# Two transformer layers with four attention mixers and a squared-ReLU MLP

A Trainium2 kernel in Tile, and a series of changes to it. Each change is traced through the code, then its result is given.

For each layer `attention` runs four mixers and their gates from one planned stream. `add_rows` then adds the `out` projection to the rows `X`, `norm` makes the transposed operand, and `up` and `add_product` compute the MLP in four blocks of 1024 hidden columns. In `mm3` and `add_product` each fp32 operand comes split into `hi` and `lo`, and three matmuls stand for one product. `add_product` takes seven products of half-size operands per block; `left_sums` and `right_sums` yield their operands while the next block's `up` is traced (the last block's after the last `up`), and VectorE adds the results into `X`. Weights arrive by DMA, ScalarE and VectorE split them, and TensorE accumulates in PSUM. Tiles of one tag share a fixed number of slots, and a slot is released only after every access to its tile.

## The inputs

The reference program's inputs, by name, type and shape:

~~~text
x: float32 [1, 512, 1024]
attn_norm_g: float32 [2, 1024]
w_in: float32 [2, 1024, 7552]
a_qk_norm_g: float32 [2, 2, 64]
a_sink: float32 [2, 8]
b_qk_norm_g: float32 [2, 2, 64]
c_qk_norm_g: float32 [2, 2, 32]
c_lambda: float32 [2, 4, 32]
c_subln_g: float32 [2, 64]
d_qk_norm_g: float32 [2, 2, 64]
d_rel_bias: float32 [2, 4, 15, 31]
w_branch_a: float32 [2, 512, 1024]
w_branch_b: float32 [2, 128, 1024]
w_branch_c: float32 [2, 256, 1024]
w_branch_d: float32 [2, 256, 1024]
w_out: float32 [2, 1024, 1024]
mlp_norm_g: float32 [2, 1024]
w_up: float32 [2, 1024, 4096]
w_down: float32 [2, 4096, 1024]
~~~

## The kernel

This version passes the check below. Parts that the changes do not touch are left out, as marked.

~~~python
import math
from contextlib import ExitStack
import numpy as np
import concourse.bass as bass
import concourse.tile as tile
from concourse import mybir
from concourse.masks import make_identity
F32 = mybir.dt.float32
F32R = mybir.dt.float32r
I32 = mybir.dt.int32
AF = mybir.ActivationFunctionType
ALU = mybir.AluOpType
AX = mybir.AxisListType
PSUM = bass.MemoryType.PSUM
DRAM = bass.MemoryType.DRAM
P = 128
S = 512
NT = S // P
D = 1024
KD = D // P
DEPTH = 2
MLP = 4096
EPS = 1e-6
BIG = 1e30
TOP = 3.0e38
RSQRT_MAGIC = float(0x5F3759DF)
A_Q, A_K, A_V = 0, 512, 640
B_Q, B_K, B_V = 768, 1152, 1536
C_Q, C_K, C_V = 1920, 2176, 2432
D_Q, D_K, D_V = 2688, 2944, 3200
GATES = 3456
class Weights:
    def __init__(self):
        self.units = []
        self.size = 0
    def add(self, layer, name, k0, kk, segs):
        n = sum(w for _, w in segs)
        off = self.size
        self.units.append((off, layer, name, k0, kk, tuple(segs), n))
        self.size += P * kk * n
        return off, n
    def pack(self, mats):
        flat = np.empty(self.size, np.float32)
        for off, layer, name, k0, kk, segs, n in self.units:
            rows = mats[name][layer][k0 * P:(k0 + kk) * P].reshape(kk, P, -1)
            dst = flat[off:off + P * kk * n].reshape(P, kk, n)
            c = 0
            for s, w in segs:
                dst[:, :, c:c + w] = rows[:, :, s:s + w].transpose(1, 0, 2)
                c += w
        return flat
TOTAL_W = DEPTH * (D * 7552 + (512 + 128 + 256 + 256) * D + D * D + 2 * D * MLP)
NSTACK, NV, NPROB, NPT, NYS = 6, 3, 9, 5, 13
NQK = 4
CHAIN = 9.0
NPOOL = 5
NQS = 2
EVAC = 'act'
NLO, NHI, NRAW = 4, 4, 3
NLEFT, NRIGHT, NSPLIT = 3, 6, 2
BACKLOG = 1.0
STREAM = "D0 gD1 D1 A0 A1 gD2 zD2 gD0 zD0 zD1 B0 B1 B2 gA0 zA0 gA2 C0 zA2 gA1 zA1 C1 gB1 zB1 gC1 gB2 gB0 zB0 zB2 gC0 zC1 zC0 gC2 zC2"
class Job:
    def __init__(self, left):
        self.left = left
class Pair:
    def __init__(self, scored, done):
        self.turn, self.left, self.scored, self.done = 0, 2, scored, done
class Plan:
    def __init__(self):
        self.t = {"pe": 0.0, "dve": 0.0, "act": 0.0, "pool": 0.0}
        self.tasks = []
        self.free = {}
    def use(self, engine, us):
        self.t[engine] = max(self.t[engine], self.t["pe"]) + us
    def take(self, what, n=1):
        self.free[what] -= n
        assert self.free[what] >= 0, what
    def give(self, what, n=1):
        self.free[what] += n
    def has(self, what, n=1):
        return lambda: self.free[what] >= n
    def add(self, priority, gen):
        self.tasks.append([priority, len(self.tasks), gen, 0.0])
        self.tasks.sort(key=lambda x: (x[0], x[1]))
    def run(self):
        while self.tasks:
            best, wake = None, None
            for x in self.tasks:
                if callable(x[3]):
                    if x[3]():
                        best = x
                        break
                elif x[3] <= self.t["pe"]:
                    best = x
                    break
                else:
                    wake = x[3] if wake is None else min(wake, x[3])
            if best is None:
                assert wake is not None, "the plan cannot go on"
                self.t["pe"] = wake
                continue
            try:
                got = next(best[2])
            except StopIteration:
                self.tasks.remove(best)
                continue
            if callable(got):
                best[3] = got
            else:
                late = max(0.0, max(self.t["dve"], self.t["act"]) - self.t["pe"])
                best[3] = self.t["pe"] + BACKLOG * late + got if got else 0.0
def size(ap):
    n = 1
    for d in ap.shape[1:]:
        n *= d
    return n
def lambda_init(layer):
    return 0.8 - 0.6 * math.exp(-0.3 * layer)
class Net:
    def __init__(self, ctx, tc, ins, out, depth=DEPTH):
# ... lines 122 to 126 left out
        pool = lambda name, bufs, **kw: ctx.enter_context(tc.tile_pool(name=name, bufs=bufs, **kw))
# ... lines 128 to 134 left out
    def setup(self):
        nc, c, I = self.nc, self.const, self.ins
        self.ident = c.tile([P, P], F32, name="ident")
        make_identity(nc, self.ident)
        self.ident_r = c.tile([P, P], F32R, name="ident_r")
        nc.vector.tensor_copy(self.ident_r, self.ident)
        self.rope64n = c.tile([P, 2, NT, 32], F32, name="rope64n")
        self.rope32n = c.tile([P, 2, NT, 16], F32, name="rope32n")
        nc.sync.dma_start(self.rope64n, I["rope64n"])
        nc.sync.dma_start(self.rope32n, I["rope32n"])
        self.blk = c.tile([P, 2], F32, name="blk")
# ... lines 146 to 148 left out
    def balanced_copy(self, out, in_):
        self.turn ^= 1
        if self.turn:
            self.nc.scalar.copy(out, in_)
        else:
            self.nc.vector.tensor_copy(out, in_)
    def act(self, n):
        self.plan.use("act", 0.06 + n / 1230)
    def dve(self, n, fast=False):
        self.plan.use("dve", 0.07 + n / (1920 if fast else 960))
    def pe(self, n):
        self.plan.t["pe"] += n / 2400
    def split(self, hi, lo, src):
        self.nc.scalar.copy(hi, src)
        self.nc.vector.tensor_tensor(lo, src, hi.bitcast(F32), op=ALU.subtract)
        self.act(size(src))
        self.dve(size(src))
    def transpose(self, out, in_):
        short = in_.dtype == F32R
        self.nc.tensor.transpose(out, in_, self.ident_r if short else self.ident)
        self.pe(128 if short else 256)
    def rsqrt(self, pool, ss, n, scale, tag, eng=None):
        nc = self.nc
        eng = eng or nc.gpsimd
        y = pool.tile([P, n], F32, name=f"rs_y_{tag}", tag=f"rs_y_{tag}")
        v = pool.tile([P, n], F32, name=f"rs_v_{tag}", tag=f"rs_v_{tag}")
        w = pool.tile([P, n], F32, name=f"rs_w_{tag}", tag=f"rs_w_{tag}")
# ... lines 176 to 183 left out
    def unit(self, layer, name, k0, kk, segs):
        nc = self.nc
        off, n = self.W.add(layer, name, k0, kk, segs)
        raw = self.wp.tile([P, kk, n], F32, name="w_raw", tag="w_raw", bufs=NRAW)
        hi = self.wp.tile([P, kk, n], F32R, name="w_hi", tag="w_hi", bufs=NHI)
        lo = self.wp.tile([P, kk, n], F32R, name="w_lo", tag="w_lo", bufs=NLO)
# ... lines 190 to 195 left out
        return hi, lo
    def chunk(self, layer, name, k0, kt, segs, order=None):
        n = sum(w for _, w in segs)
        kk = max(1, min(kt, 768 // n))
        while kt % kk:
            kk -= 1
        got = []
        starts = range(0, kt, kk)
        if order:
            starts = sorted(starts, key=lambda k: max(order.index(k + j) for j in range(kk)))
        for k in starts:
            hi, lo = self.unit(layer, name, k0 + k, kk, segs)
            got += [(k + j, hi[:, j, :], lo[:, j, :]) for j in range(kk)]
        return got
    @staticmethod
    def col_chunks(start, total):
        c, left = start, total
        while left:
            w = 384 if left >= 384 else left
            yield c, w
            c += w
            left -= w
    def mm3(self, ps, st, mv, first, last):
        nc = self.nc
        nc.tensor.matmul(ps, st[0], mv[0], start=first, stop=False)
        nc.tensor.matmul(ps, st[0], mv[1], start=False, stop=False)
        nc.tensor.matmul(ps, st[1], mv[0], start=False, stop=last)
        self.pe(3 * size(mv[0]))
    def tm_steps(self, ps, act, toks, units):
        for i, (k, hi, lo) in enumerate(units):
            self.mm3(ps, (act[0][:, k, toks], act[1][:, k, toks]), (hi, lo), i == 0, i == len(units) - 1)
            if i % 2:
                yield 0
    def fm_steps(self, ps, act, units, c0, toks=slice(0, S)):
        for i, (k, hi, lo) in enumerate(units):
            self.mm3(ps, (hi[:, c0:c0 + P], lo[:, c0:c0 + P]), (act[0][:, k, toks], act[1][:, k, toks]),
                     i == 0, i == len(units) - 1)
            if i % 2:
                yield 0
    def tm_group(self, *args):
        for _ in self.tm_steps(*args):
            pass
    def fm_group(self, *args):
        for _ in self.fm_steps(*args):
            pass
    def squares(self, pool, x, ms):
        junk = pool.tile([P, x.shape[1]], F32, name="norm_sq", tag="norm_sq", bufs=1)
        self.nc.scalar.activation(junk, x, AF.Square, scale=D ** -0.5, accum_out=ms)
    def load_gain(self, pool, gain):
        g = pool.tile([P, D], F32, name="norm_g", tag="norm_g", bufs=1)
        self.nc.sync.dma_start(g, gain.partition_broadcast(P))
        return g
    def norm(self, pool, X, ms, g):
        nc = self.nc
        hi = self.hp.tile([P, KD, S], F32R, name="h_hi", tag="h_hi")
        lo = self.hp.tile([P, KD, S], F32R, name="h_lo", tag="h_lo")
        stt = nc.vector.scalar_tensor_tensor
        for t in range(NT):
            small = lambda name: pool.tile([P, 1], F32, name=name, tag=name, bufs=4)
            v, vh, y, w = small("norm_v"), small("norm_vh"), small("norm_y"), small("norm_w")
            nc.vector.tensor_scalar(v, ms[t][0], EPS, None, op0=ALU.add)
            for part in ms[t][1:]:
                nc.vector.tensor_tensor(v, v, part, op=ALU.add)
            nc.vector.tensor_scalar(y.bitcast(I32), v.bitcast(I32), -0.5, RSQRT_MAGIC, op0=ALU.mult, op1=ALU.add)
            nc.vector.tensor_scalar_mul(vh, v, -0.5)
            for _ in range(3):
                stt(w, y, y, vh, op0=ALU.mult, op1=ALU.mult)
                stt(y, w, 1.5, y, op0=ALU.add, op1=ALU.mult)
            for half in range(2):
                cs = slice(half * S, half * S + S)
                h = pool.tile([P, S], F32, name="norm_h", tag="norm_h", bufs=4)
                stt(h, X[t][:, cs], y, g[:, cs], op0=ALU.mult, op1=ALU.mult)
                ps = self.sps.tile([P, 4, P], F32, name="tp", tag="s")
                for j in range(4):
                    self.transpose(ps[:, j, :], h[:, j * P:(j + 1) * P])
                self.split(hi[:, half * 4:half * 4 + 4, t * P:(t + 1) * P],
                           lo[:, half * 4:half * 4 + 4, t * P:(t + 1) * P], ps)
        return hi, lo
    def load_gains(self, pool, layer):
        nc, I = self.nc, self.ins
        self.gain = {}
        for m, dh in (("a", 64), ("b", 64), ("c", 32), ("d", 64)):
            t = pool.tile([P, 2, dh], F32, name=f"gain_{m}", bufs=1)
            nc.sync.dma_start(t.rearrange("p a d -> p (a d)"),
                              I[f"{m}_qk_norm_g"][layer].rearrange("a d -> (a d)").partition_broadcast(P))
            self.gain[m] = t
        self.sink = pool.tile([P, 8], F32, name="sink", bufs=1)
        nc.sync.dma_start(self.sink, I["a_sink"][layer].partition_broadcast(P))
        self.nsink = pool.tile([P, 8], F32, name="nsink", bufs=1)
        nc.vector.tensor_scalar_mul(self.nsink, self.sink, -1.0)
        lam = pool.tile([P, 4, 32], F32, name="lam", bufs=1)
        nc.sync.dma_start(lam.rearrange("p a d -> p (a d)"),
                          I["c_lambda"][layer].rearrange("a d -> (a d)").partition_broadcast(P))
        pr = pool.tile([P, 2, 32], F32, name="lam_pr", bufs=1)
        nc.vector.tensor_tensor(pr, lam[:, 0:4:2, :], lam[:, 1:4:2, :], op=ALU.mult)
        sm = pool.tile([P, 2], F32, name="lam_sm", bufs=1)
        nc.vector.tensor_reduce(sm, pr, axis=AX.X, op=ALU.add)
        ex = pool.tile([P, 2], F32, name="lam_ex", bufs=1)
        nc.scalar.activation(ex, sm, AF.Exp)
        self.nlam = pool.tile([P, 1], F32, name="nlam", bufs=1)
        nc.vector.tensor_tensor(self.nlam, ex[:, 1:2], ex[:, 0:1], op=ALU.subtract)
        nc.vector.tensor_scalar(self.nlam, self.nlam, -lambda_init(layer), None, op0=ALU.add)
        self.subln = pool.tile([P, 1], F32, name="subln", bufs=1)
        for half in range(2):
            nc.sync.dma_start(self.subln[half * 64:half * 64 + 64, :],
                              I["c_subln_g"][layer].rearrange("(d o) -> d o", o=1))
        nc.vector.tensor_scalar_mul(self.subln, self.subln, 1.0 - lambda_init(layer))
    def rope_tables(self, pool, m, cs):
# ... lines 304 to 306 left out
        cg = pool.tile([P, NT, 2, dh], F32, name="cg", tag="cg", bufs=1)
        sg = pool.tile([P, NT, 2, dh], F32, name="sg", tag="sg", bufs=1)
# ... lines 309 to 319 left out
    def flat_gain(self, pool):
        g = self.gain["d"]
        t = pool.tile([P, 2, 64], F32, name="dgain", bufs=1)
        self.nc.vector.tensor_scalar_mul(t[:, 0, :], g[:, 0, :], -(64 ** -0.5))
        self.nc.vector.tensor_copy(t[:, 1, :], g[:, 1, :])
        return t
    def qk_norm(self, pool, ps, t, nq, nk, dh, rope=None, flat=None):
# ... lines 327 to 330 left out
        qn = pool.tile([P, nh, dh], F32, name="qk_n", tag="qk_n", bufs=NQK)
        nc.scalar.copy(qn, ps[:, 0:n].rearrange("p (h d) -> p h d", d=dh))
        sq = pool.tile([P, nh, dh], F32, name="qk_sq", tag="qk_sq", bufs=2)
# ... lines 334 to 336 left out
        ss = pool.tile([P, nh], F32, name="qk_ss", tag="qk_ss", bufs=2)
# ... lines 338 to 357 left out
    def halves(self, pool, o, nq, nk, dh):
# ... lines 359 to 361 left out
        if dh == 64:
            b = pool.tile([P, nq + 2 * nk, 2 * dh], F32R, name="qk_s", tag="qk_s", bufs=NQS)
# ... lines 364 to 370 left out
        else:
            b = pool.tile([P, nq + nk, 3 * dh], F32R, name="qk_s", tag="qk_s", bufs=NQS)
# ... lines 373 to 382 left out
    def project(self, pool, layer, job, order, segs, nq, nk, dh, rope=None, flat=None, plain=False, vcols=True):
# ... lines 384 to 402 left out
        stacks = [pool.tile([P, 2, S], F32 if plain else F32R, name="stack", tag="stack", bufs=NSTACK) for _ in range(count)]
# ... lines 404 to 413 left out
        if vcols:
            vt = pool.tile([P, NT, 4, 64], F32 if plain else F32R, name="v", tag="v", bufs=NV)
# ... lines 416 to 419 left out
        for t in range(NT):
            toks = slice(t * P, (t + 1) * P)
            tm_width = width if order != "col" else n
            ps = self.mm.tile([P, S], F32, name="mm", tag="mm")
# ... lines 424 to 436 left out
        if vcols and order == "col":
            ps = self.mm.tile([P, S], F32, name="mm", tag="mm")
# ... lines 439 to 442 left out
    def turn_heads(self, job, stacks, os, t, blocks, rows, order):
        yield CHAIN
        for s, st in enumerate(stacks):
            tp = self.sps.tile([P, 2, 2, P], os[0].dtype, name="tp", tag="s")
# ... lines 447 to 466 left out
    def evacuate(self, out, in_):
        if EVAC == "act" or EVAC == "bal" and self.plan.t["act"] <= self.plan.t["dve"]:
            self.nc.scalar.copy(out, in_)
            self.act(size(in_))
        else:
            self.nc.vector.tensor_copy(out, in_)
            self.dve(size(in_))
    def turn_values(self, pool, job, ps, vt):
        v_t = pool.tile([P, S], F32, name="v_t", tag="pt", bufs=NPT)
        self.nc.scalar.copy(v_t.rearrange("p (b g e) -> p g b e", b=4, e=4), ps.rearrange("p (g b e) -> p g b e", b=4, e=4))
        yield 0.5
        tp = self.sps.tile([P, NT, P], F32, name="tp", tag="s")
        for t in range(NT):
            self.transpose(tp[:, t, :], v_t[:, t * P:(t + 1) * P])
        for v in range(2):
            src = tp.rearrange("p t (h d) -> p t h d", d=64)[:, :, v, :]
            self.split(vt[:, :, 3 * v, :], vt[:, :, 1 + v, :], src)
        job.left -= 1
        yield 0
    def drop_heads(self, job, n=None):
        n = job.slots if n is None else n
        self.plan.give("stack", n)
        job.slots -= n
    def drop_values(self, job):
        self.plan.give("v", job.vslots)
    def scores(self, ps, q, ks, qc, kc):
        for i, k in enumerate(ks):
            self.nc.tensor.matmul(ps, q[:, qc], k[:, kc], start=i == 0, stop=i == len(ks) - 1)
            self.pe(size(ps))
    def values(self, pool, yp, prob_of, blocks, vt, half, first, last):
# ... lines 497 to 499 left out
        def turn(kb, qbs):
            n = len(qbs) * P
            tp = self.sps.tile([P, S], F32, name="tp", tag="s")
            for i, qb in enumerate(qbs):
                self.transpose(tp[:, i * P:(i + 1) * P], prob_of(qb, kb))
            hi = pool.tile([P, S], F32R, name="pt_hi", tag="pt", bufs=NPT)
            lo = pool.tile([P, S], F32R, name="pt_lo", tag="pt", bufs=NPT)
            self.split(hi[:, 0:n], lo[:, 0:n], tp[:, 0:n])
            queue.append((kb, qbs[0] * P, n, hi, lo))
        def product(start, end):
            kb, q0, n, hi, lo = queue.pop(0)
            v = vt[:, kb, 2 * half:2 * half + 2, :].rearrange("p a d -> p (a d)")
            o = yp[:, q0:q0 + n]
            mm(o, v, hi[:, 0:n], start=start, stop=False, skip_group_check=True)
            mm(o, v, lo[:, 0:n], start=False, stop=end, skip_group_check=True)
            self.pe(2 * n)
# ... lines 516 to 521 left out
    def y_tiles(self, pool):
        return (pool.tile([P, S], F32R, name="y_hi", tag="ys", bufs=NYS),
                pool.tile([P, S], F32R, name="y_lo", tag="ys", bufs=NYS))
    def gather(self, pool, yp, y, half):
        here, there = (slice(64 * h, 64 * h + 64) for h in (half, 1 - half))
        rest = pool.tile([P, S], F32, name="y_rest", tag="prob2", bufs=1)
        self.nc.scalar.copy(rest[here, :], yp[there, :])
        self.nc.vector.tensor_tensor(y[here, :], yp[here, :], rest[here, :], op=ALU.add)
        self.act(S)
        self.dve(S)
    def may_store(self, m):
        return lambda: self.plan.free["ys"] >= 2
    def store(self, pool, m, src, back=lambda x: x):
        self.plan.take("ys", 2)
        self.need_y[m] -= 2
        y = self.y_tiles(pool)
        self.split(back(y[0]), back(y[1]), src)
        self.ys[m].append(y)
    def local_head(self, pool, m, pair, jobs, q, k, vt, mask_of, sink, half, back=None):
# ... lines 541 to 545 left out
        negm = pool.tile([P, NT], F32, name="negm", tag="negm", bufs=3)
        den = pool.tile([P, NT], F32, name="den", tag="den", bufs=3)
        probs = []
        for b in range(NT):
            k0, k1 = max(0, b - 1), min(NT, b + 2)
            n = (k1 - k0) * P
            sp = self.sps.tile([P, S], F32, name="s", tag="s")
            self.scores(sp[:, 0:n], q, k, slice(b * P, (b + 1) * P), slice(k0 * P, k1 * P))
            pr = pool.tile([P, S], F32, name="prob", tag="prob", bufs=NPROB)
# ... lines 555 to 567 left out
        if sink is not None:
            es = pool.tile([P, NT], F32, name="es", tag="es", bufs=2)
            nc.scalar.activation(es, negm, AF.Exp, bias=self.sink[:, sink:sink + 1])
            nc.vector.tensor_tensor(den, den, es, op=ALU.add)
        rd = pool.tile([P, NT], F32, name="rden", tag="rden", bufs=3)
# ... lines 573 to 579 left out
        yp = self.yps.tile([P, S], F32, name="y", tag="y")
# ... lines 581 to 586 left out
        if half == 0:
            yield plan.has("prob")
            plan.take("prob")
            pair.y = pool.tile([P, S], F32, name="y_sum", tag="prob", bufs=NPROB)
# ... lines 591 to 601 left out
    def mixer_a(self, pool, layer):
        nc, plan = self.nc, self.plan
        memo = {}
        def rope():
            if "r" not in memo:
                memo["r"] = self.rope_tables(pool, "a", self.rope64n)
            return memo["r"]
# ... lines 609 to 615 left out
        def mask_of():
            if "m" not in memo:
                memo["m"] = pool.tile([P, 384], F32, name="mask_a", tag="mask", bufs=1)
                nc.sync.dma_start(memo["m"], self.ins["mask_a"])
            mask = memo["m"]
            return lambda b, k0: mask[:, (k0 - b + 1) * P:(min(NT, b + 2) - b + 1) * P]
        for p in range(4):
            def scored(p=p):
                self.drop_heads(jobs[1 if p else 0], 1)
                if p == 3:
                    self.drop_heads(jobs[0])
# ... lines 627 to 631 left out
    def mixer_d(self, pool, layer):
# ... lines 633 to 636 left out
        for p in range(2):
# ... lines 638 to 640 left out
            def mask_of(half, p=p, pair=pair):
                if half == 0:
                    pair.full = pool.tile([P, 2, 896], F32, name="d_full", tag="mask", bufs=1)
                    for h in range(2):
                        nc.sync.dma_start(pair.full[:, h, :], I["mask_d"])
                        plan.take("prob")
                        bias = pool.tile([P, 384], F32, name="d_bias", tag="prob", bufs=NPROB)
# ... lines 648 to 662 left out
        def rope():
            if "r" not in memo:
                memo["r"] = self.rope_tables(pool, "b", self.rope64n)
            return memo["r"]
# ... lines 667 to 673 left out
    def dilated(self, pool, jobs):
        nc, plan = self.nc, self.plan
        yield lambda: all(j.left == 0 for j in jobs) and plan.free["prob"] >= 6
        mask = pool.tile([P, 896 + 256], F32, name="mask_b", tag="mask", bufs=1)
# ... lines 678 to 680 left out
        for i in range(2):
# ... lines 682 to 684 left out
            den = pool.tile([P, NT, 2], F32, name="den2", tag="den2", bufs=2)
            dsum = pool.tile([P, NT], F32, name="den", tag="den", bufs=3)
            rd = pool.tile([P, NT], F32, name="rden", tag="rden", bufs=3)
            wide = []
            thin = [pool.tile([P, 2, 2 * P], F32, name="prob_n", tag="prob", bufs=NPROB) for _ in range(2)]
            for c in range(NT):
                cs = slice(c * P, (c + 1) * P)
                sp = self.sps.tile([P, S], F32, name="s", tag="s")
# ... lines 693 to 697 left out
                sq = self.sps.tile([P, S], F32, name="s", tag="s")
# ... lines 699 to 702 left out
                m0 = pool.tile([P, 2], F32, name="negm2", tag="negm2", bufs=4)
                pw = pool.tile([P, S], F32, name="prob", tag="prob", bufs=NPROB)
# ... lines 705 to 727 left out
            yp = self.yps.tile([P, S], F32, name="y", tag="y")
# ... lines 729 to 731 left out
            for g in (1, 2):
                tp = self.sps.tile([P, S], F32, name="tp", tag="s")
                for c in range(NT):
                    self.transpose(tp[:, c * P:(c + 1) * P], thin[c // 2][:, c % 2, (g - 1) * P:g * P])
                pt = pool.tile([P, S], F32, name="pt_p", tag="pt", bufs=NPT)
# ... lines 737 to 748 left out
            if i == 0:
                plan.take("prob")
                y = pool.tile([P, S], F32, name="y_sum", tag="prob", bufs=NPROB)
# ... lines 752 to 762 left out
        def rope():
            if "r" not in memo:
                memo["r"] = self.rope_tables(pool, "c", self.rope32n)
            return memo["r"]
# ... lines 767 to 775 left out
    def differential(self, pool, job, pair, i):
# ... lines 777 to 780 left out
        for b in range(NT):
            negm = pool.tile([P, 2], F32, name="negm2", tag="negm2", bufs=4)
            den = pool.tile([P, 2], F32, name="denc", tag="denc", bufs=3)
            sps = [self.sps.tile([P, S], F32, name="s", tag="s") for _ in range(2)]
# ... lines 785 to 787 left out
            for c in range(2):
                nc.vector.tensor_reduce(negm[:, c:c + 1], sps[c], axis=AX.X, op=ALU.min)
                pr = pool.tile([P, S], F32, name="prob", tag="prob", bufs=NPROB) if c == 0 else \
                    pool.tile([P, S], F32, name="prob2", tag="prob2", bufs=1)
# ... lines 792 to 795 left out
            rd = pool.tile([P, 2], F32, name="rdenc", tag="rdenc", bufs=3)
# ... lines 797 to 811 left out
        yp = self.yps.tile([P, S], F32, name="y", tag="y")
# ... lines 813 to 817 left out
        if i == 0:
            plan.take("prob")
            pair.y = pool.tile([P, S], F32, name="y_sum", tag="prob", bufs=NPROB)
# ... lines 821 to 827 left out
        ysq = pool.tile([P, S], F32, name="c_y2", tag="prob2", bufs=1)
# ... lines 829 to 831 left out
        sp = self.sps.tile([P, S], F32, name="s", tag="s")
# ... lines 833 to 835 left out
        ms = pool.tile([P, 2 * NT], F32, name="c_ms", tag="c_ms", bufs=2)
        nc.vector.tensor_copy(ms, sp[:, 0:2 * NT])
        r = self.rsqrt(pool, ms, 2 * NT, 1.0 / 64, "c")
        rb = pool.tile([P, 2 * NT, 64], F32, name="c_rb", tag="prob2", bufs=1)
# ... lines 840 to 842 left out
        tp = self.sps.tile([P, NT, P], F32, name="tp", tag="s")
# ... lines 844 to 849 left out
    def gates(self, pool, layer, m, c0, w):
        nc, plan = self.nc, self.plan
        units = self.chunk(layer, "in", 0, KD, [(GATES + m * D + c0, w)])
        for f in range(0, w, P):
# ... lines 854 to 856 left out
            gp = self.mm.tile([P, S], F32, name="mm", tag="mm")
            yield from self.fm_steps(gp, self.hT, units, f)
            sg = pool.tile([P, S], F32, name="sig", tag="ys", bufs=NYS)
# ... lines 860 to 862 left out
    def branch(self, pool, layer, m, c0, w, merged, turn):
# ... lines 864 to 867 left out
        for f in range(0, w, P):
            ft = (c0 + f) // P
            sg = self.sig[m][c0 + f]
            zp = self.mm.tile([P, S], F32, name="mm", tag="mm")
# ... lines 872 to 887 left out
    def attention(self, layer):
        nc, tc, I, plan = self.nc, self.tc, self.ins, self.plan
        with tc.tile_pool(name=f"attn{layer}", bufs=1) as pool:
            self.load_gains(pool, layer)
            merged = pool.tile([P, KD, S], F32, name="merged")
            plan.free = {"stack": NSTACK, "v": NV, "prob": NPROB, "y": 1, "ys": NYS}
            stream = [(x.lower() if x[0] in "gz" else x) for x in STREAM.split()]
            self.order = []
            for x in stream:
                m = "abcd".find(x[0].lower())
                if x[0] in "ABCD" and m not in self.order:
                    self.order.append(m)
            self.need_y = {0: 8, 1: 2, 2: 4, 3: 4}
            self.need_sig = {m: KD for m in range(4)}
            self.need_z = {m: 3 for m in range(4)}
            self.ys = {m: [] for m in range(4)}
            self.sig = {m: {} for m in range(4)}
            self.merges = []
            made = {}
            for m in self.order:
                name = "abcd"[m]
                for i, x in enumerate(getattr(self, f"mixer_{name}")(pool, layer)):
                    made[f"{name.upper()}{i}"] = x
            for i, c in enumerate(self.col_chunks(0, D)):
                done = [x for x in stream if x[0] == "z" and x[2] == str(i)]
                for m, name in enumerate("abcd"):
                    made[f"g{name}{i}"] = self.gates(pool, layer, m, *c)
                    made[f"z{name}{i}"] = self.branch(pool, layer, m, *c, merged, done.index(f"z{name}{i}"))
            stream = [made[x] for x in stream]
            def all_of():
                for x in stream:
                    yield from x
            plan.add(5, all_of())
            plan.run()
            hi = self.hp.tile([P, KD, S], F32R, name="m_hi", tag="h_hi")
            lo = self.hp.tile([P, KD, S], F32R, name="m_lo", tag="h_lo")
            for f in self.merges:
                nc.scalar.activation(hi[:, f, :], merged[:, f, :], AF.Copy, scale=0.5)
                nc.vector.scalar_tensor_tensor(lo[:, f, :], merged[:, f, :], 0.5, hi[:, f, :].bitcast(F32),
                                               op0=ALU.mult, op1=ALU.subtract)
        return hi, lo
    def add_rows(self, pool, X, act, layer, name, k0, ms=None, order=None, out=None):
        nc = self.nc
        chunks = list(self.col_chunks(0, D)) if ms is None else [(0, 256), (256, 384), (640, 384)]
        for i, (c0, w) in enumerate(chunks):
            units = self.chunk(layer, name, k0, KD, [(c0, w)], order)
            for t in range(NT):
                ps = self.mm.tile([P, S], F32, name="mm", tag="mm")
                self.tm_group(ps[:, 0:w], act, slice(t * P, (t + 1) * P), units)
                x = X[t][:, c0:c0 + w]
                nc.vector.tensor_tensor(x, x, ps[:, 0:w], op=ALU.add)
                if out is not None:
                    nc.sync.dma_start(out[t * P:(t + 1) * P, c0:c0 + w], x)
                if ms is not None:
                    part = pool.tile([P, 1], F32, name=f"ms{i}", tag=f"ms{i}", bufs=4)
                    self.squares(pool, x, part)
                    ms[t].append(part)
    def up(self, pool, layer, j, u):
        nc = self.nc
        for c0, w in self.col_chunks(0, D):
            units = self.chunk(layer, "up", 0, KD, [(j * D + c0, w)])
            tiles = [self.mm.tile([P, S], F32, name="mm", tag="mm") for _ in range(w // P)] if j == 0 and c0 == 0 else None
            if tiles:
                for ts in (slice(0, S // 2), slice(S // 2, S)):
                    for f in range(w // P):
                        self.fm_group(tiles[f][:, ts], self.hT, units, f * P, ts)
            for f in range(0, w, P):
                ft = (c0 + f) // P
                if tiles:
                    ps = tiles[f // P]
                else:
                    ps = self.mm.tile([P, S], F32, name="mm", tag="mm")
                    self.fm_group(ps, self.hT, units, f)
                r = pool.tile([P, S], F32, name="relu", tag="relu", bufs=2)
                nc.scalar.activation(r, ps, AF.Relu)
                nc.scalar.activation(u[:, ft, :], r, AF.Square)
                yield
    def left_sums(self, pool, x, eng):
        h, kh = S // 2, KD // 2
        x11, x12, x21, x22 = x[:, 0:kh, 0:h], x[:, kh:, 0:h], x[:, 0:kh, h:], x[:, kh:, h:]
        def put(src):
            hi = pool.tile([P, kh, h], F32R, name="l_hi", tag="l_hi", bufs=NLEFT)
            lo = pool.tile([P, kh, h], F32R, name="l_lo", tag="l_lo", bufs=NLEFT)
            self.split(hi, lo, src)
            return hi, lo
        def total(a, b, op):
            s = pool.tile([P, kh, h], F32, name="l_sum", tag="l_sum", bufs=2)
            eng.tensor_tensor(s, a, b, op=op)
            return s
        yield put(x11)
        s1 = total(x21, x22, ALU.subtract)
        yield put(s1)
        s2 = total(s1, x11, ALU.subtract)
        yield put(s2)
        yield put(total(s2, x12, ALU.add))
        yield put(total(x11, x21, ALU.subtract))
        yield put(x12)
        yield put(x22)
    def right_sums(self, pool, layer, name, k0, eng):
        nc = self.nc
        kk, n = 2, D // 2
        def load(kh, nh):
            got = []
            for k in range(k0 + kh * 4, k0 + kh * 4 + 4, kk):
                off, _ = self.W.add(layer, name, k, kk, [(nh * n, n)])
                raw = pool.tile([P, kk, n], F32, name="r_raw", tag="r_raw", bufs=NRIGHT)
                nc.sync.dma_start(raw, self.ins["wflat"][off:off + P * kk * n].rearrange("(p k n) -> p k n", p=P, k=kk))
                got.append(raw)
            return got
        def put(raws):
            got = []
            for raw in raws:
                hi = pool.tile([P, kk, n], F32R, name="r_hi", tag="r_hi", bufs=NSPLIT)
                lo = pool.tile([P, kk, n], F32R, name="r_lo", tag="r_lo", bufs=NSPLIT)
                self.split(hi, lo, raw)
                got += [(hi[:, k, :], lo[:, k, :]) for k in range(kk)]
            return got
        def add(to, of):
            for a, b in zip(to, of):
                eng.tensor_tensor(a, a, b, op=ALU.add)
        w11 = load(0, 0)
        yield put(w11)
        w12 = load(0, 1)
        add(w11, w12)
        yield put(w11)
        w22 = load(1, 1)
        add(w11, w22)
        yield put(w11)
        yield put(w22)
        add(w12, w22)
        yield put(w12)
        w21 = load(1, 0)
        yield put(w21)
        add(w11, w21)
        yield put(w11)
    def add_product(self, pool, X, x, layer, name, k0, alone, ms=None, out=None):
        nc = self.nc
        n = D // 2
        bank = {}
        def onto(t, nh, ps, op, last=False):
            x = X[t][:, nh * n:nh * n + n]
            nc.vector.tensor_tensor(x, x, ps, op=op)
            if last and out is not None:
                nc.sync.dma_start(out[t * P:(t + 1) * P, nh * n:nh * n + n], x)
            if last and ms is not None:
                part = pool.tile([P, 1], F32, name=f"ms{len(ms[t])}", tag=f"ms{len(ms[t])}", bufs=4)
                self.squares(pool, x, part)
                ms[t].append(part)
        eng = nc.gpsimd if alone else nc.vector
        left, right = self.left_sums(pool, x, nc.vector), self.right_sums(pool, layer, name, k0, eng)
        for p, ((hi, lo), w) in enumerate(zip(left, right)):
            if p in (0, 1):
                bank[p] = [self.sps.tile([P, S], F32, name="u", tag="s") for _ in range(2)]
            ps = bank[p % 2] if p < 5 else [self.mm.tile([P, S], F32, name="mm", tag="mm") for _ in range(2)]
            fresh = p in (0, 1, 5, 6)
            for k, (whi, wlo) in enumerate(w):
                first, end = fresh and k == 0, k == len(w) - 1
                for q in range(2):
                    toks = slice(q * P, (q + 1) * P)
                    for i, (a, b) in enumerate(((hi, whi), (hi, wlo), (lo, whi))):
                        nc.tensor.matmul(ps[q], a[:, k, toks], b, start=first and i == 0, stop=end and i == 2,
                                         skip_group_check=True)
                        self.pe(n)
            for q in range(2):
                if p == 0:
                    onto(q, 0, ps[q], ALU.add)
                elif p == 1:
                    onto(2 + q, 1, ps[q], ALU.add)
                elif p == 2:
                    onto(q, 1, ps[q], ALU.subtract)
                elif p == 3:
                    onto(q, 1, ps[q], ALU.add, True)
                elif p == 4:
                    onto(2 + q, 0, ps[q], ALU.add)
                    onto(2 + q, 1, ps[q], ALU.subtract, True)
                elif p == 5:
                    onto(q, 0, ps[q], ALU.add, True)
                else:
                    onto(2 + q, 0, ps[q], ALU.add, True)
            yield
    def run(self):
        nc, tc, I = self.nc, self.tc, self.ins
        x_dram = [I["x"][t * P:(t + 1) * P, :] for t in range(NT)]
        with tc.tile_pool(name="first", bufs=1) as pool:
            X = [pool.tile([P, D], F32, name=f"x0_{t}") for t in range(NT)]
            nc.sync.dma_start(X[0], x_dram[0])
            g = self.load_gain(pool, I["attn_norm_g"][0])
            for t in range(1, NT):
                nc.sync.dma_start(X[t], x_dram[t])
            self.setup()
            ms = []
            for t in range(NT):
                ms.append([pool.tile([P, 1], F32, name="ms0", tag="ms0", bufs=4)])
                self.squares(pool, X[t], ms[t][0])
            self.hT = self.norm(pool, X, ms, g)
        for layer in range(self.depth):
            act = self.attention(layer)
            last = layer == self.depth - 1
            with tc.tile_pool(name=f"mlp{layer}", bufs=1) as pool:
                X = [pool.tile([P, D], F32, name=f"x_{t}") for t in range(NT)]
                for t in range(NT):
                    nc.sync.dma_start(X[t], x_dram[t])
                g = self.load_gain(pool, I["mlp_norm_g"][layer])
                ms = [[] for _ in range(NT)]
                self.add_rows(pool, X, act, layer, "out", 0, ms, self.merges)
                self.hT = self.norm(pool, X, ms, g)
                if not last:
                    g = self.load_gain(pool, I["attn_norm_g"][layer + 1])
                prev = None
                for j in range(4):
                    u = pool.tile([P, KD, S], F32, name="u", tag="u", bufs=2)
                    for _ in self.up(pool, layer, j, u):
                        if prev is not None:
                            next(prev, None)
                    end = j == 3
                    ms = [[] for _ in range(NT)] if end and not last else None
                    prev = self.add_product(pool, X, u, layer, "down", j * KD, end, ms, self.out if end and last else None)
                for _ in prev:
                    pass
                if not last:
                    xs = self.dram.tile([S, D], F32, name=f"x_save{layer}")
                    x_dram = [xs[t * P:(t + 1) * P, :] for t in range(NT)]
                    for t in range(NT):
                        nc.sync.dma_start(x_dram[t], X[t])
                    self.hT = self.norm(pool, X, ms, g)
PLACE = np.arange(S)
TOKEN = PLACE // P * P + 4 * (PLACE % 32) + PLACE % P // 32
GRID = np.stack([TOKEN[16 * (np.arange(P) // 4) + 4 * b + np.arange(P) % 4] for b in range(NT)])
GRID_ROW, GRID_COL = GRID // 64, GRID % 64
def constants():
    def rope(tokens, dim):
        inv = (np.float32(10000.0) ** (-np.arange(0, dim, 2, dtype=np.float32) / np.float32(dim))).astype(np.float32)
        ang = (tokens[..., None].astype(np.float32) * inv).astype(np.float32)
        return np.ascontiguousarray(np.stack([np.cos(ang), np.sin(ang)], axis=1).astype(np.float32))
# ... lines 1122 to 1127 left out
    c["mask_b2"] = np.concatenate([far(np.abs(i - j) > 64), far((i - j) % 4 != 0)], axis=1)
    parts = []
    for b, k0, n in ((1, 0, 3), (0, 0, 2), (3, 2, 2)):
        q = GRID_COL[b][:, None]
        k = GRID_COL[k0:k0 + n].reshape(1, -1)
        c0 = np.clip(q - 8, 0, 48)
        parts.append(far((k < c0) | (k >= c0 + 16)))
    c["mask_d"] = np.concatenate(parts, axis=1)
    return {k: np.ascontiguousarray(v) for k, v in c.items()}
def relative(bias):
    n, h = bias.shape[:2]
    dr = GRID_ROW[0:3].reshape(1, -1) - GRID_ROW[1][:, None] + 7
    dc = GRID_COL[0:3].reshape(1, -1) - GRID_COL[1][:, None] + 15
    wide = np.concatenate([bias.reshape(n, h, -1), np.zeros((n, h, 1), bias.dtype)], axis=2)
    return np.ascontiguousarray(wide[:, :, np.where((dc >= 0) & (dc < 31), dr * 31 + dc, 15 * 31)])
SMALL = ["attn_norm_g", "a_qk_norm_g", "a_sink", "b_qk_norm_g", "c_qk_norm_g", "c_lambda", "c_subln_g",
         "d_qk_norm_g", "mlp_norm_g"]
def kernel(**inputs):
# ... lines 1146 to 1148 left out
    arrays = {"x": np.ascontiguousarray(a["x"].reshape(S, D)[TOKEN]), "rel": relative(a["d_rel_bias"]), **{k: a[k] for k in SMALL}, **constants()}
    nc = bacc.Bacc("TRN2", target_bir_lowering=False, num_devices=1)
    shapes = {k: v.shape for k, v in arrays.items()} | {"wflat": (TOTAL_W,)}
    ins = {k: nc.dram_tensor(f"in_{k}", s, F32, kind="ExternalInput").ap() for k, s in shapes.items()}
    out = nc.dram_tensor("out_y", (S, D), F32, kind="ExternalOutput").ap()
# ... lines 1154 to 1164 left out
~~~

## The check

Each version is built for the chip and then run in the instruction-level simulator with its race detector on. The run must end, and the outputs must be finite and agree with the reference within bounds. A version can fail by a data race (a PSUM bank conflict among them), a semaphore race, a deadlock, NaN or inf, wrong values, a read of memory that it has not written, or a refusal by the build. The simulator fills memory that was never written with NaN and refuses most reads of bytes that still belong to an earlier tile. Tile gives a tile its slot at its first write; tiles of one tag take their slots in the order in which the code first writes them, while other ready work may be reordered; a deadlock over slots is found when the kernel is built.

## Change 1, to the kernel above

~~~diff
--- before.py
+++ after.py
@@ -962,16 +962,16 @@
                 nc.scalar.activation(r, ps, AF.Relu)
                 nc.scalar.activation(u[:, ft, :], r, AF.Square)
                 yield
+    def left_split(self, pool, src):
+        hi, lo = (pool.tile([P, KD // 2, S // 2], F32R, name=x, tag="left", bufs=NLEFT) for x in ("l_hi", "l_lo"))
+        self.split(hi, lo, src)
+        return hi, lo
     def left_sums(self, pool, x, eng):
         h, kh = S // 2, KD // 2
         x11, x12, x21, x22 = x[:, 0:kh, 0:h], x[:, kh:, 0:h], x[:, 0:kh, h:], x[:, kh:, h:]
-        def put(src):
-            hi = pool.tile([P, kh, h], F32R, name="l_hi", tag="l_hi", bufs=NLEFT)
-            lo = pool.tile([P, kh, h], F32R, name="l_lo", tag="l_lo", bufs=NLEFT)
-            self.split(hi, lo, src)
-            return hi, lo
+        put = lambda src: self.left_split(pool, src)
         def total(a, b, op):
-            s = pool.tile([P, kh, h], F32, name="l_sum", tag="l_sum", bufs=2)
+            s = pool.tile([P, kh, h], F32, name="l_sum", tag="left", bufs=NLEFT)
             eng.tensor_tensor(s, a, b, op=op)
             return s
         yield put(x11)
~~~

The change moves the splitting of a left operand into a new method, `left_split`, and puts `l_hi`, `l_lo` and `l_sum` under one tag, `left`, with `NLEFT` slots. Two things are to be checked: whether every first write to a `left` tile gets a slot whose release does not depend on that write, and whether each `l_sum` tile keeps its bytes until the next `total` has read it.

Every `left` tile is `[P, 4, 256]` in a four-byte type, 4 KiB, so one slot size serves all three names. `add_product` takes a product's operands from `zip(left, right)` and emits its matmuls before it asks for the next pair. Products 0 to 4 put one sum at most beside `l_hi` and `l_lo`: three tiles for `NLEFT` = 3. Splitting `s1` finds `s1` and the pair of product 0 in the slots, and waits for product 0's matmuls. Writing `s2` finds `s1` and the pair of product 1, and waits for product 1's matmuls. `s3` waits likewise for product 2. Of the `left` tiles those matmuls read only earlier ones, and every later write waits at most for a split, a `total` or a product that precedes it in the code, so no release depends on the waiting write.

Between `s1` and `s2` the only `left` writes are the two of product 1, which fill the other two slots. `s1` is read by its split and by `total(s1, x11, ALU.subtract)`, and its slot is released only after that read. `s2` is held in the same way until `total(s2, x12, ALU.add)`; the last two sums are read only by their own splits.

Verdict: it passes the check.

Result: the version passed the check.

## Change 2, on top of change 1

~~~diff
--- before.py
+++ after.py
@@ -57,7 +57,7 @@
 NQS = 2
 EVAC = 'act'
 NLO, NHI, NRAW = 4, 4, 3
-NLEFT, NRIGHT, NSPLIT = 3, 6, 2
+NLEFT, NRIGHT, NSPLIT = 8, 6, 2
 BACKLOG = 1.0
 STREAM = "D0 gD1 D1 A0 A1 gD2 zD2 gD0 zD0 zD1 B0 B1 B2 gA0 zA0 gA2 C0 zA2 gA1 zA1 C1 gB1 zB1 gC1 gB2 gB0 zB0 zB2 gC0 zC1 zC0 gC2 zC2"
 class Job:
@@ -245,7 +245,7 @@
         g = pool.tile([P, D], F32, name="norm_g", tag="norm_g", bufs=1)
         self.nc.sync.dma_start(g, gain.partition_broadcast(P))
         return g
-    def norm(self, pool, X, ms, g):
+    def norm(self, pool, X, ms, g, tag="norm_h", bufs=2):
         nc = self.nc
         hi = self.hp.tile([P, KD, S], F32R, name="h_hi", tag="h_hi")
         lo = self.hp.tile([P, KD, S], F32R, name="h_lo", tag="h_lo")
@@ -933,7 +933,8 @@
             units = self.chunk(layer, name, k0, KD, [(c0, w)], order)
             for t in range(NT):
                 ps = self.mm.tile([P, S], F32, name="mm", tag="mm")
-                self.tm_group(ps[:, 0:w], act, slice(t * P, (t + 1) * P), units)
+                for k, (row, hi, lo) in enumerate(units):
+                    self.mm3(ps[:, 0:w], act(row, t), (hi, lo), k == 0, k == KD - 1)
                 x = X[t][:, c0:c0 + w]
                 nc.vector.tensor_tensor(x, x, ps[:, 0:w], op=ALU.add)
                 if out is not None:
@@ -1020,21 +1021,14 @@
         yield put(w21)
         add(w11, w21)
         yield put(w11)
-    def add_product(self, pool, X, x, layer, name, k0, alone, ms=None, out=None):
+    def add_product(self, pool, X, x, layer, name, k0):
         nc = self.nc
         n = D // 2
         bank = {}
-        def onto(t, nh, ps, op, last=False):
+        def onto(t, nh, ps, op):
             x = X[t][:, nh * n:nh * n + n]
             nc.vector.tensor_tensor(x, x, ps, op=op)
-            if last and out is not None:
-                nc.sync.dma_start(out[t * P:(t + 1) * P, nh * n:nh * n + n], x)
-            if last and ms is not None:
-                part = pool.tile([P, 1], F32, name=f"ms{len(ms[t])}", tag=f"ms{len(ms[t])}", bufs=4)
-                self.squares(pool, x, part)
-                ms[t].append(part)
-        eng = nc.gpsimd if alone else nc.vector
-        left, right = self.left_sums(pool, x, nc.vector), self.right_sums(pool, layer, name, k0, eng)
+        left, right = self.left_sums(pool, x, nc.vector), self.right_sums(pool, layer, name, k0, nc.vector)
         for p, ((hi, lo), w) in enumerate(zip(left, right)):
             if p in (0, 1):
                 bank[p] = [self.sps.tile([P, S], F32, name="u", tag="s") for _ in range(2)]
@@ -1056,14 +1050,14 @@
                 elif p == 2:
                     onto(q, 1, ps[q], ALU.subtract)
                 elif p == 3:
-                    onto(q, 1, ps[q], ALU.add, True)
+                    onto(q, 1, ps[q], ALU.add)
                 elif p == 4:
                     onto(2 + q, 0, ps[q], ALU.add)
-                    onto(2 + q, 1, ps[q], ALU.subtract, True)
+                    onto(2 + q, 1, ps[q], ALU.subtract)
                 elif p == 5:
-                    onto(q, 0, ps[q], ALU.add, True)
+                    onto(q, 0, ps[q], ALU.add)
                 else:
-                    onto(2 + q, 0, ps[q], ALU.add, True)
+                    onto(2 + q, 0, ps[q], ALU.add)
             yield
     def run(self):
         nc, tc, I = self.nc, self.tc, self.ins
@@ -1089,27 +1083,32 @@
                     nc.sync.dma_start(X[t], x_dram[t])
                 g = self.load_gain(pool, I["mlp_norm_g"][layer])
                 ms = [[] for _ in range(NT)]
-                self.add_rows(pool, X, act, layer, "out", 0, ms, self.merges)
-                self.hT = self.norm(pool, X, ms, g)
+                mine = lambda k, t: tuple(x[:, k, t * P:(t + 1) * P] for x in act)
+                self.add_rows(pool, X, mine, layer, "out", 0, ms, self.merges)
+                self.hT = self.norm(pool, X, ms, g, "r_raw", NRIGHT)
                 if not last:
                     g = self.load_gain(pool, I["attn_norm_g"][layer + 1])
                 prev = None
                 for j in range(4):
                     u = pool.tile([P, KD, S], F32, name="u", tag="u", bufs=2)
-                    for _ in self.up(pool, layer, j, u):
-                        if prev is not None:
+                    for i, _ in enumerate(self.up(pool, layer, j, u)):
+                        if prev is not None and (j < 3 or i):
                             next(prev, None)
-                    end = j == 3
-                    ms = [[] for _ in range(NT)] if end and not last else None
-                    prev = self.add_product(pool, X, u, layer, "down", j * KD, end, ms, self.out if end and last else None)
-                for _ in prev:
-                    pass
+                    if j < 3:
+                        prev = self.add_product(pool, X, u, layer, "down", j * KD)
+                parts = {}
+                for kh in range(2):
+                    for th in range(2):
+                        parts[kh, th] = self.left_split(pool, u[:, 4 * kh:4 * kh + 4, th * (S // 2):(th + 1) * (S // 2)])
+                act = lambda k, t: tuple(x[:, k % 4, t % 2 * P:t % 2 * P + P] for x in parts[k // 4, t // 2])
+                ms = [[] for _ in range(NT)] if not last else None
+                self.add_rows(pool, X, act, layer, "down", 3 * KD, ms, None, self.out if last else None)
                 if not last:
                     xs = self.dram.tile([S, D], F32, name=f"x_save{layer}")
                     x_dram = [xs[t * P:(t + 1) * P, :] for t in range(NT)]
                     for t in range(NT):
                         nc.sync.dma_start(x_dram[t], X[t])
-                    self.hT = self.norm(pool, X, ms, g)
+                    self.hT = self.norm(pool, X, ms, g, "r_raw", NRIGHT)
 PLACE = np.arange(S)
 TOKEN = PLACE // P * P + 4 * (PLACE % 32) + PLACE % P // 32
 GRID = np.stack([TOKEN[16 * (np.arange(P) // 4) + 4 * b + np.arange(P) % 4] for b in range(NT)])
~~~

The change raises `NLEFT` to eight, computes the last `down` block through `add_rows` on four `left_split` pairs, and gives `norm` two parameters. Two things are to be checked: whether the `left` ring can hold all eight tiles of `parts` until `add_rows` last reads them, and whether `prev` runs all seven products of the third block although the `j == 3` loop skips its first `next`.

`parts` comes from four `left_split` calls, eight `left` tiles of 4 KiB, and `NLEFT` is 8. That is 32 KiB, as much as the kernel above spent on 3 + 3 + 2 slots of this size. The earlier holders belong to the third block's products, whose matmuls precede `parts` in the code and read none of it, so all eight writes get slots. No later line in this layer writes a `left` tile. `act(row, t)` picks `parts[k // 4, t // 2]` for rows 0 to 7, matching the slices of `u`. Chunk widths of 256 and 384 give `kk` = 2, hence four units for `NHI` = `NLO` = 4.

`up` yields once per 128 columns of 384 + 384 + 256, eight times. At `j == 3` the test `(j < 3 or i)` drops `i` = 0 and leaves seven `next` calls. `add_product` yields after each of seven products, so the seventh call runs product 6 with its `onto` adds, and only the end of the generator remains.

Verdict: it passes the check.

Result: the version passed the check.

## Change 3, on top of change 2

~~~diff
--- before.py
+++ after.py
@@ -261,9 +261,10 @@
             for _ in range(3):
                 stt(w, y, y, vh, op0=ALU.mult, op1=ALU.mult)
                 stt(y, w, 1.5, y, op0=ALU.add, op1=ALU.mult)
+            both = pool.tile([P, 2, S], F32, name=tag, tag=tag, bufs=bufs)
             for half in range(2):
                 cs = slice(half * S, half * S + S)
-                h = pool.tile([P, S], F32, name="norm_h", tag="norm_h", bufs=4)
+                h = both[:, half, :]
                 stt(h, X[t][:, cs], y, g[:, cs], op0=ALU.mult, op1=ALU.mult)
                 ps = self.sps.tile([P, 4, P], F32, name="tp", tag="s")
                 for j in range(4):
@@ -926,9 +927,8 @@
                 nc.vector.scalar_tensor_tensor(lo[:, f, :], merged[:, f, :], 0.5, hi[:, f, :].bitcast(F32),
                                                op0=ALU.mult, op1=ALU.subtract)
         return hi, lo
-    def add_rows(self, pool, X, act, layer, name, k0, ms=None, order=None, out=None):
+    def add_rows(self, pool, X, act, layer, name, k0, ms=None, order=None, out=None, chunks=((0, 256), (256, 384), (640, 384))):
         nc = self.nc
-        chunks = list(self.col_chunks(0, D)) if ms is None else [(0, 256), (256, 384), (640, 384)]
         for i, (c0, w) in enumerate(chunks):
             units = self.chunk(layer, name, k0, KD, [(c0, w)], order)
             for t in range(NT):
~~~

The change makes `norm` write both halves into one tile, `both`, under the caller's `tag` and `bufs`, and gives `add_rows` one default `chunks` tuple. Two things are to be checked: whether `both` and the weight loads of `right_sums` can share the `r_raw` slots in size and in lifetime, and whether the default `chunks` cover each column of `out` exactly once in the last layer.

`both` is `[P, 2, S]` in F32, 2 × 512 × 4 = 4 KiB, and a load in `right_sums` is `[P, 2, 512]`, also 4 KiB. Inside the `mlp` pool both use `r_raw` with `NRIGHT` = 6. The first `norm` writes four `both` tiles before any load; each is released after its eight transposes. A block loads `w11`, `w12` and `w22`, six slots, and then `w21`, whose two slots come from tiles that `add(w12, w22)` and `put(w12)` have finished with. The final `norm` follows all seven products of block 2, so every load before it has its readers earlier in the code. In the `first` pool the default gives two 4 KiB slots, and the third row tile waits only for the transposes of the first.

The default `chunks` are 0 to 256, 256 to 640 and 640 to 1024, so each column of `out` is stored once per row tile. Widths 256 and 384 give `kk` = 2 and four units, which `NHI` = `NLO` = 4 hold.

Verdict: it passes the check.

Result: the version passed the check.

## Change 4, on top of change 2

~~~diff
--- before.py
+++ after.py
@@ -261,9 +261,10 @@
             for _ in range(3):
                 stt(w, y, y, vh, op0=ALU.mult, op1=ALU.mult)
                 stt(y, w, 1.5, y, op0=ALU.add, op1=ALU.mult)
+            both = pool.tile([P, 2, S], F32, name=tag, tag=tag, bufs=bufs)
             for half in range(2):
                 cs = slice(half * S, half * S + S)
-                h = pool.tile([P, S], F32, name="norm_h", tag="norm_h", bufs=4)
+                h = both[:, half, :]
                 stt(h, X[t][:, cs], y, g[:, cs], op0=ALU.mult, op1=ALU.mult)
                 ps = self.sps.tile([P, 4, P], F32, name="tp", tag="s")
                 for j in range(4):
@@ -926,9 +927,8 @@
                 nc.vector.scalar_tensor_tensor(lo[:, f, :], merged[:, f, :], 0.5, hi[:, f, :].bitcast(F32),
                                                op0=ALU.mult, op1=ALU.subtract)
         return hi, lo
-    def add_rows(self, pool, X, act, layer, name, k0, ms=None, order=None, out=None):
+    def add_rows(self, pool, X, act, layer, name, k0, ms=None, order=None, out=None, chunks=((0, 256), (256, 384), (640, 384))):
         nc = self.nc
-        chunks = list(self.col_chunks(0, D)) if ms is None else [(0, 256), (256, 384), (640, 384)]
         for i, (c0, w) in enumerate(chunks):
             units = self.chunk(layer, name, k0, KD, [(c0, w)], order)
             for t in range(NT):
@@ -1102,7 +1102,7 @@
                         parts[kh, th] = self.left_split(pool, u[:, 4 * kh:4 * kh + 4, th * (S // 2):(th + 1) * (S // 2)])
                 act = lambda k, t: tuple(x[:, k % 4, t % 2 * P:t % 2 * P + P] for x in parts[k // 4, t // 2])
                 ms = [[] for _ in range(NT)] if not last else None
-                self.add_rows(pool, X, act, layer, "down", 3 * KD, ms, None, self.out if last else None)
+                self.add_rows(pool, X, act, layer, "down", 3 * KD, ms, None, self.out if last else None, ((0, S), (S, S)))
                 if not last:
                     xs = self.dram.tile([S, D], F32, name=f"x_save{layer}")
                     x_dram = [xs[t * P:(t + 1) * P, :] for t in range(NT)]
~~~

The change makes `norm` write both halves into one tile, `both`, under the caller's tag, and has the last `down` block call `add_rows` with two 512-column chunks. Two things are to be checked: whether `both` and the loads of `right_sums` can share the `r_raw` slots, and whether `w_hi` and `w_lo` have slots for all units of one `chunk` call until their last token tile.

`both` is 2 × 512 × 4 = 4 KiB, the size of a `[P, 2, 512]` load. Its readers are eight transposes, and the loads before the last `norm` have their readers earlier in the code, so the six `r_raw` slots serve both.

In the last `add_rows`, `n` = 512, so `min(kt, 768 // n)` gives `kk` = 1 and `chunk` makes eight units, with `NHI` = `NLO` = 4. Rows 0 to 3 take all four `w_hi` slots. Each of these tiles is read for every `t` from 0 to 3, so none is released before the matmuls of `t` = 3.

Those need a fourth `mm` tile, one PSUM bank each. The Trainium skill's page "PSUM — Partial Sum Buffer" counts eight banks; `bank[0]` and `bank[1]` need four in `self.sps` and `self.yps` needs one, so `self.mm` has three at most. Token tiles 0, 1 and 2 hold them, each waiting for row 4. Row 4 waits for the fifth `w_hi`, that tile for `t` = 3, and `t` = 3 for an `mm` slot: the circle is closed.

Verdict: it deadlocks.

Result: the version deadlocked.

~~~text
DeadlockException: Deadlock detected!
Tile w_hi_9260 (needed by I-9263, InstTensorCopy from kernel.py::162) is waiting for a slot of tag 'w_hi' (without tag= or offset=, a tile's tag is its name) of pool 'wp' (bufs=4); all of that tag's slots are held by w_hi_9236, w_hi_9242, w_hi_9248, w_hi_9254.
Tile w_raw_9277 (needed by I-9280, InstDMACopy from kernel.py::190) is waiting for a slot of tag 'w_raw' (without tag= or offset=, a tile's tag is its name) of pool 'wp' (bufs=3); all of that tag's slots are held by w_raw_9259, w_raw_9265, w_raw_9271.
Tile mm_9370 (needed by I-9371, InstMatmult from kernel.py::220) is waiting for a slot of tag 'mm' (without tag= or offset=, a tile's tag is its name) of pool 'mm' (bufs=3); all of that tag's slots are held by mm_9283, mm_9312, mm_9341.
[cut]
~~~
